# A change to a kernel

A Trainium2 kernel in raw Bass for eight cores. Each change is traced through the code before it is run; then its result is given, and at the end why.

## The inputs

From the reference program:

~~~python
D_MODEL = 1024
BATCH = 4
SEQ = 4096
DEPTH = 1
MEM_LEN = 256
RET_WIDTH = D_MODEL // 2
RET_HEADS = 4
RET_DK = RET_WIDTH // RET_HEADS
RET_DV = RET_WIDTH // RET_HEADS
SB_WIDTH = D_MODEL - RET_WIDTH
SB_HEADS = 8
SB_DH = SB_WIDTH // SB_HEADS
MIX_WIDTH = RET_WIDTH + SB_WIDTH
IN_COLS = 4 * RET_WIDTH + 3 * SB_WIDTH
X_HEADS = 4
X_DH = D_MODEL // X_HEADS
D_FF = 4 * D_MODEL
CHUNK = 128
Q_BLOCK = 128
ROPE_BASE = 10000.0
EPS = 1e-6
def setup_inputs(seed: int = 0) -> dict:
    key = jax.random.key(seed)
    ks = jax.random.split(key, 20)
    def w(k, shape, fan_in):
        return jax.random.normal(k, shape, jnp.float32) * (fan_in ** -0.5)
    def gain(k, shape):
        return 1.0 + 0.02 * jax.random.normal(k, shape, jnp.float32)
    x = jax.random.normal(ks[0], (BATCH, SEQ, D_MODEL), jnp.float32)
    mem = jax.random.normal(ks[1], (BATCH, MEM_LEN, D_MODEL), jnp.float32)
    offset = jax.random.randint(ks[2], (BATCH,), 0, 1024, dtype=jnp.int32)
    positions = (offset[:, None] + jnp.arange(SEQ, dtype=jnp.int32)[None, :]).astype(jnp.int32)
    return {
        "x": x,
        "mem": mem,
        "positions": positions,
        "g_mix": gain(ks[3], (DEPTH, D_MODEL)),
        "w_in": w(ks[4], (DEPTH, D_MODEL, IN_COLS), D_MODEL),
        "ret_gn_g": gain(ks[5], (DEPTH, RET_HEADS, RET_DV)),
        "sb_q_g": gain(ks[6], (DEPTH, SB_HEADS, SB_DH)),
        "sb_k_g": gain(ks[7], (DEPTH, SB_HEADS, SB_DH)),
        "w_out": w(ks[8], (DEPTH, MIX_WIDTH, D_MODEL), MIX_WIDTH),
        "g_xattn": gain(ks[9], (DEPTH, D_MODEL)),
        "g_mem": gain(ks[10], (DEPTH, D_MODEL)),
        "w_xq": w(ks[11], (DEPTH, D_MODEL, D_MODEL), D_MODEL),
        "w_xkv": w(ks[12], (DEPTH, D_MODEL, 2 * D_MODEL), D_MODEL),
        "xq_g": gain(ks[13], (DEPTH, X_HEADS, X_DH)),
        "xk_g": gain(ks[14], (DEPTH, X_HEADS, X_DH)),
        "w_xo": w(ks[15], (DEPTH, D_MODEL, D_MODEL), D_MODEL),
        "g_mlp": gain(ks[16], (DEPTH, D_MODEL)),
        "w_up": w(ks[17], (DEPTH, D_MODEL, D_FF), D_MODEL),
        "w_down": w(ks[18], (DEPTH, D_FF, D_MODEL), D_FF),
    }
~~~

## The kernel

This version passes the check below. Parts that the changes do not touch are left out, as marked.

~~~python
import numpy as np
import ml_dtypes
from contextlib import ExitStack
import concourse.bass as bass
import concourse.mybir as mybir
from concourse.bass_utils import run_bass_kernel_spmd
F32 = mybir.dt.float32
BF16 = mybir.dt.bfloat16
I32 = mybir.dt.int32
AF = mybir.ActivationFunctionType
ALU = mybir.AluOpType
AX = mybir.AxisListType
D = 1024
SEQ = 4096
NB = 32
EPS = 1e-6
NEG = -30000.0
MAGIC = 12582912.0
G_MIX, G_XA, G_MLP, G_MEM, G_XQ, G_XK, G_GN, G_SQ, G_SK = 0, 8, 16, 24, 32, 40, 48, 52, 56
# ... lines 20 to 31 stand in the diff
        'ro': [512, 512, 384, 256, 128], 'kv': [128] * 16, 'xk': [256] * 16, 'xkn': [256, 256], 'xv': [512] * 8,
        'wo': [512] * 8, 'xq': [512] * 8, 'wx': [512] * 8, 'oft': [128] * 8, 'hft': [128] * 8, 'xst': [32] * 8,
        'xs': [256] * 4, 'pt': [128] * 4, 'xa': [512] * 2}
# ... lines 35 to 37 left out
EVEN_PIECES = ['rk', 'rv', 'sk', 'sv']
OWN_PIECES = ['rk', 'rq', 'rv', 'rg', 'sk', 'sq', 'sv']
W_COL = {'rq': 0, 'rk': 512, 'rv': 1024, 'rg': 1536, 'sq': 2048, 'sk': 2560, 'sv': 3072}
PIECE_ID = {p: i for i, p in enumerate(OWN_PIECES)}
W0_HOME = {'sk': 2, 'rk': 3, 'rv': 4, 'sv': 5, 'rg': 6, 'rq': 7, 'sq': -1}
RING = []
for T in (2, 3, 4, 5, MEMT, 6, 7):
# ... lines 45 to 51 left out
    kind, T = key[0], key[1]
# ... lines 53 to 65 left out
    for i, key in put:
# ... lines 67 to 137 left out
def with_followers(mains):
    out = []
    due = []
    for i, (key, fol) in enumerate(mains):
        out.append(key)
        due += [(i + d, n, f) for n, (d, f) in enumerate(fol)]
        now = [x for x in due if x[0] <= i]
        out += [x[2] for x in now]
        due = [x for x in due if x[0] > i]
    for x in sorted(due, key=lambda x: x[0]):
        out.append(x[2])
# ... lines 149 to 158 stand in the diff
BASE = [sum(NST[:i]) for i in range(16)]
STEPS = [(i, step) for i in range(16) for step in range(NST[i])]
TILE = [BASE[4 * o] for o in range(4)] + [len(STEPS)]
def geo(t):
    i, step = STEPS[t]
    vt, pr = GEO[i]
    kb = 4 * vt + 3 - step
    di = kb - 4 * vt
    n0 = 128 * di if di >= 0 else 0
    return i, step, vt, pr, kb, di, n0, slice(n0, 512), step == NST[i] - 1
TILES = [0, 1, 2, 3, 4, 5, MEMT, 6, 7]
NEXT = dict(zip(TILES, TILES[1:] + [None]))
WINDOWS = [
    ('open', None, [('fs', 0, 0), ('fs', 0, 1), ('fr', 0, 0), ('fr', 0, 1), ('fh', 0, 0), ('fh', 0, 1), ('ft', 0, 0), ('ft', 0, 1),
                    ('ra', 0), ('fs', 0, 2), ('fs', 0, 3), ('fr', 0, 2), ('fr', 0, 3), ('fh', 0, 2), ('fh', 0, 3), ('ft', 0, 2),
                    ('ft', 0, 3), ('rc', 0)]
# ... lines 175 to 177 left out
    ('woven', 2, with_followers(projection_mains(MEMT, 6) + projection_mains(6, 7) + projection_mains(7, None))),
    ('woven', 3, with_followers(cross_mains(2) + cross_mains(0) + cross_mains(1))),
    ('open', None, with_followers(cross_mains(3))),
# ... lines 181 to 202 stand in the diff
            if k == ('fh', 1, 1):
                res += [('ws', p) for p in ('sk', 'rk', 'rv', 'sv', 'rq', 'rg', 'sq')]
            if k == ('rq', 1, 3):
                res += [('wl', 0), ('wl', 1)]
            if k == ('sq', 1, 3):
                res.append(('wl', 2))
            if k == LAST_RING:
                res.append(('ow', 0))
            if k == ('sv', 7, 3):
# ... lines 212 to 221 left out
ALL = [k for _, _, jobs in WINDOWS for k in jobs]
JOB = {}
# ... lines 224 to 235 left out
FRONT = {k: i for i, k in enumerate([k for k in ALL if k[0] == 'fs'])}
TNORM = {k: i for i, k in enumerate([k for k in ALL if k[0] in ('sk', 'sq', 'ro', 'xk')])}
RSN = {}
NORMED = {}
# ... lines 240 to 245 left out
        NORMED[k] = len(NORMED)
# ... lines 247 to 250 left out
O_ORDER = [2, 0, 1, 3]
O_RANK = {o: i for i, o in enumerate(O_ORDER)}
def share(jobs, lo, hi):
# ... lines 254 to 257 left out
    res = []
# ... lines 259 to 289 left out
FT_BY = {FRONT[('fs',) + k[1:]]: k for k in ALL if k[0] == 'ft'}
SIG_N = SIG
HT_BY = {8 * O_RANK[k[1]] + (4 if k[0] == 'hft' else 0) + k[2]: k for k in ALL if k[0] in ('oft', 'hft')}
XSN = {k[1:]: i for i, k in enumerate([k for k in ALL if k[0] == 'xs'])}
XS_BY = {i: ('xs',) + k for k, i in XSN.items()}
PT_BY = {XSN[k[1:]]: k for k in ALL if k[0] == 'pt'}
# ... lines 296 to 302 left out
        before = [a for a, nxt in NEXT.items() if nxt == k[1]]
# ... lines 304 to 314 left out
def build_program():
# ... lines 316 to 318 left out
        return nc.dram_tensor(name, list(shape), dt, kind="ExternalInput").ap()
# ... lines 320 to 347 left out
    def sb(name, shape, dt):
        return es.enter_context(nc.sbuf_tensor('s_' + name, list(shape), dt))
    sm = {n: es.enter_context(nc.semaphore(n)) for n in SEMS}
    ps = es.enter_context(nc.psum_tensor("ps", [128, 8, 512], F32))
    def bank(b):
        return ps[:, b, :]
    def bankbf(b):
        return ps[:, b, :].bitcast(BF16)
    KV = sb("KV", [128, 32768], BF16)
    AM = sb("AM", [128, 24576], BF16)
    PR = sb("PR", [128, 47104], BF16)
    st = sb("st", [128, 128], F32)
# ... lines 360 to 373 left out
    def skT(T):
        return KV[:, T * 4096:T * 4096 + 2048].rearrange("p (g t) -> p g t", g=4)
    def svv(T):
        return KV[:, T * 4096 + 2048:(T + 1) * 4096].rearrange("p (b c) -> p b c", b=4)
# ... lines 378 to 385 stand in the diff
    AMf = AM[:, 0:16384].bitcast(F32)
    ANG, TURN, COST, SINT = [AMf[:, i * 2048:(i + 1) * 2048] for i in range(4)]
    at = [0]
    def cut(n):
        at[0] += n
        return PR[:, at[0] - n:at[0]]
    ring = [cut(4096).rearrange("p (k n) -> p k n", k=8) for _ in range(3)]
    XT = [cut(2048).bitcast(F32) for _ in range(2)]
    HB = [cut(1024) for _ in range(2)]
# ... lines 395 to 402 left out
    RAW = [cut(1024).bitcast(F32) for _ in range(3)]
    SQ = [cut(512) for _ in range(2)]
    RS = [cut(1024).bitcast(F32) for _ in range(2)]
    SIGB = cut(1024).bitcast(F32)
    Sf = cut(1024).bitcast(F32)
    Sb = cut(512)
    CSN = cut(1024).bitcast(F32).rearrange("p (a b d) -> p a b d", a=2, b=4)
    assert at[0] <= 47104, at[0]
    rkb = rkbF.rearrange("p (b c) -> p b c", b=4)
# ... lines 412 to 420 stand in the diff
    xkT = cut(2048).rearrange("p (k m) -> p k m", k=8)
    xvb = cut(2048).rearrange("p (m c) -> p m c", m=2)
    XO = [cut(2048).bitcast(F32) for _ in range(4)]
    HBO = [cut(1024) for _ in range(2)]
# ... lines 425 to 431 left out
    pb = [mixF[0][:, i * 512:(i + 1) * 512] for i in range(4)]
    PBf = [x.bitcast(F32).rearrange("p (h m) -> p h m", h=2) for x in (AM[:, 0:1024], mixF[0][:, 2048:3072])]
# ... lines 434 to 449 left out
    def w0_home(p):
# ... lines 451 to 453 left out
        return KV[:, h * 4096:(h + 1) * 4096].rearrange("p (k n) -> p k n", k=8)
    def weights(key):
        T = key[1]
        if T in (0, 1):
            return w0_home(key[0])
        return ring[slot_of(RING_AT[piece_of(key)])]
    def full(e, key):
        b, i = JOB[key]
        e.wait_ge(sm['full%d' % b], i + 1)
# ... lines 463 to 476 stand in the diff
        sp.dma_start(out=invf, in_=invfd).then_inc(sm['pi_ld'], 16)
# ... lines 478 to 483 stand in the diff
                    sp.wait_ge(sm['p_end'], 4)
                    sp_x(sp, 2, b)
            for key in jobs:
                sp_job(sp, key)
            if w in (1, 2):
                sp.wait_ge(sm['a_oc'], 4 * w)
                sp.wait_ge(sm['normed'], 1 + max(n for k, n in NORMED.items() if k[0] == 'rom' and k[1] == 2 * w - 1))
                sp.dma_start(out=mixd[w - 1], in_=mixF[w - 1]).then_inc(sm['mix_st'], 16)
            if w == 4:
                sp.wait_ge(sm['a_oc'], 16)
                sp.wait_ge(sm['hm_st'], 48)
                for o2 in range(3):
                    sp.dma_start(out=KV[:, o2 * 4096:(o2 + 1) * 4096], in_=hmd[o2]).then_inc(sm['hm_ld'], 16)
        sp.wait_ge(sm['o_end'], 4)
# ... lines 498 to 505 left out
    def sp_x(sp, o, b):
        r = O_RANK[o]
        if r:
            sp.wait_ge(sm['x2_st%d' % b], 16 * r)
            sp.wait_ge(sm['h_hb'], 8 * (r - 1) + 4 + b + 1)
        sp.dma_start(out=XO[b], in_=own_rows(o, b)).then_inc(sm['xo_ld%d' % b], 16)
    def sp_job(sp, key):
# ... lines 513 to 528 stand in the diff
            if T == 2:
                sp.wait_ge(sm['rt_st'], 32)
            else:
                freed(sp, ('rk' if T % 2 else 'rq', T - 1, 3))
            sp.dma_start(out=CSN, in_=rotd[:, :, 4 * T:4 * T + 4, :]).then_inc(sm['cs_ld'], 16)
        elif kind == 'wl':
            q = key[1]
            T, p, part = RING[q]
# ... lines 537 to 542 left out
        elif kind == 'xkst':
            sp.wait_ge(sm['normed'], NORMED[('xkm', MEMT, 3)] + 1)
# ... lines 545 to 549 left out
        elif kind == 'x2s':
# ... lines 551 to 553 left out
            sp.dma_start(out=outd[o * 512 + b * 128:o * 512 + (b + 1) * 128, :], in_=XO[b]).then_inc(sm['x2_st%d' % b], 16)
# ... lines 555 to 570 left out
    def pool_program(pool):
        me = Tick(sm['self_pool'])
        pool.memset(st[:], 0.0).then_inc(sm['pool_init'], 1)
# ... lines 574 to 582 left out
        for w, (mode, o, jobs) in enumerate(WINDOWS):
            if w == 4:
                pool.drain().then_inc(sm['p_end'], 1)
                pool.wait_ge(sm['p_end'], 4)
                pool.wait_ge(sm['xkv_st'], 32)
                pool.dma_start(out=xkT, in_=xkvd[0].rearrange("p (k m) -> p k m", k=8)).then_inc(sm['xkv_ld'], 16)
                pool.dma_start(out=xvb, in_=xkvd[1].rearrange("p (m c) -> p m c", m=2)).then_inc(sm['xkv_ld'], 16)
            if w == 5:
                pool.wait_ge(sm['a_oc'], 16)
# ... lines 592 to 598 left out
        pool.drain().then_inc(sm['o_end'], 1)
        pool.wait_ge(sm['o_end'], 4)
        mlp_down(pool, 0)
        mlp_down(pool, 1)
        for c in range(2, 8):
            pool.wait_ge(sm['f_up'], 16 * (c - 1))
# ... lines 605 to 610 stand in the diff
        for t in range(lo, hi):
# ... lines 612 to 622 stand in the diff
                           in_=w_up_v[:, 4 * h:4 * h + 4, c * 512:(c + 1) * 512]).then_inc(sm['wu_ld%d' % (c % 2)], 16)
    def mlp_down(pool, c):
        for h in range(2):
            pool.dma_start(out=WDc[c % 2][:, 2 * h:2 * h + 2, :],
                           in_=w_down_v[:, 4 * c + 2 * h:4 * c + 2 * h + 2, :]).then_inc(sm['wd_ld%d' % (c % 2)], 16)
    def pool_job(pool, key, me):
        kind, T = key[0], key[1]
        if kind in ('sk', 'sq', 'ro', 'xk'):
# ... lines 631 to 634 left out
            pool.tensor_tensor(out=SQ[n % 2], in0=RAW[n % 3], in1=RAW[n % 3], op=ALU.mult).then_inc(sm['raw_sq'], 1)
        elif kind in ('rk', 'rq'):
# ... lines 637 to 643 left out
            if kind == 'rk':
                dst, dec = rkb[:, b, :], kdec
# ... lines 646 to 649 left out
            else:
                dst, dec = rqb[b % 2], qdec
# ... lines 652 to 656 left out
            pool.tensor_tensor(out=dst.rearrange("p (h d) -> p h d", h=4), in0=tA[n % 2].rearrange("p (h d) -> p h d", h=4),
                               in1=dec[:, 4 * b:4 * b + 4].unsqueeze(2).to_broadcast([128, 4, 128]),
                               op=ALU.mult).then_inc(sm['rot_done'], 1)
# ... lines 660 to 667 left out
        elif kind == 'ow' and key[1] == 0:
            full(pool, LAST_RING)
            pool.dma_start(out=WO, in_=w_out_v).then_inc(sm['wo_ld'], 16)
        elif kind == 'ow' and key[1] == 1:
            full(pool, ('sv', 7, 3))
            pool.wait_ge(sm['rot_done'], len(ROT))
            pool.dma_start(out=WQ, in_=w_xq_v).then_inc(sm['wq_ld'], 16)
            pool.dma_start(out=WX, in_=w_xo_v).then_inc(sm['wx_ld'], 16)
        elif kind == 'wl':
            q = key[1]
            Tq, p, part = RING[q]
            if Tq == MEMT:
# ... lines 680 to 685 stand in the diff
            freed(pool, key)
            if d >= 4 or r:
                full(pool, ('xst', o, d // 2 - 2) if d >= 4 else ('xst', O_ORDER[r - 1], d // 2 + 2))
            pool.tensor_tensor(out=SQX[d % 4], in0=xqT[:, d, :], in1=xqT[:, d, :], op=ALU.mult).then_inc(sm['x_sq'], 1)
    def pe_program(pe):
        pe.wait_ge(sm['id_ld'], 32)
        pe.wait_ge(sm['pool_init'], 5)
        for w, (mode, o, jobs) in enumerate(WINDOWS):
            if mode == 'open':
                if w == 5:
                    pe.wait_ge(sm['a_x'], len(STEPS))
                    pe.wait_ge(sm['a_oc'], 16)
# ... lines 698 to 702 left out
            else:
                if w == 1:
                    for b in range(5):
                        pe.wait_ge(sm['free%d' % b], OPEN_COUNT[0][b])
                pe_sweep(pe, o, jobs)
            if w == 3:
                pe.drain().then_inc(sm['p_end'], 1)
        pe.drain().then_inc(sm['o_end'], 1)
        pe.wait_ge(sm['o_end'], 4)
# ... lines 712 to 742 left out
    def pe_job(pe, key):
        kind, T = key[0], key[1]
# ... lines 745 to 752 left out
        if kind in ('ft', 'oft', 'hft'):
# ... lines 754 to 767 left out
        elif kind in ('sk', 'sq', 'rg'):
# ... lines 769 to 779 left out
        elif kind in ('rk', 'rq', 'rv', 'sv'):
# ... lines 781 to 790 left out
        elif kind in ('skn', 'sqn', 'ron'):
# ... lines 792 to 806 left out
        elif kind == 'sc':
            h, part = key[2], key[3]
# ... lines 809 to 964 left out
        if key[1] in (0, 1):
# ... lines 966 to 970 left out
    def pe_sweep(pe, o, jobs):
        lo, hi = TILE[o], TILE[o + 1]
        T = 2 * o + 1
# ... lines 974 to 980 left out
        def scores(t):
            i, step, vt, pr, kb, di, n0, cs, last = geo(t)
            if t >= 1:
                pe.wait_ge(sm['a_E'], t)
# ... lines 985 to 991 left out
            ins.then_inc(sm['a_z'], 1)
        def within(t):
            i, step, vt, pr, kb, di, n0, cs, last = geo(t)
            pe.wait_ge(sm['a_L'], t + 1)
            if step == 0 and t:
                pe.wait_ge(sm['a_x'], t)
            for hh in range(2):
                ins = pe.matmul(bank(2 + hh)[:, cs], negU[:], Lb[t % 2][:, hh, cs], start=step == 0, stop=True, skip_group_check=True)
            ins.then_inc(sm['a_u'], 1)
        def complement(t):
            i, step, vt, pr, kb, di, n0, cs, last = geo(t)
            if last:
                return
            pe.wait_ge(sm['a_x'], t + 1)
            for hh in range(2):
                pe.matmul(bank(2 + hh)[:, cs], stri[:], Lb[t % 2][:, hh, cs], start=False, stop=True, skip_group_check=True)
        def values(t):
# ... lines 1009 to 1022 stand in the diff
        scores(lo)
        scores(lo + 1)
        for t in range(lo, hi):
# ... lines 1026 to 1036 left out
    def act_program(act):
        me = Tick(sm['self_act'])
        act.wait_ge(sm['pool_init'], 5)
        for w, (mode, o, jobs) in enumerate(WINDOWS):
            if w == 1:
                act.wait_ge(sm['const_ld'], 144)
                act.wait_ge(sm['rt_st'], 32)
# ... lines 1044 to 1048 left out
            if w == 3:
                act.drain().then_inc(sm['p_end'], 1)
        act.drain().then_inc(sm['o_end'], 1)
        act.wait_ge(sm['o_end'], 4)
        for c in range(8):
# ... lines 1054 to 1056 left out
            for n in range(16):
# ... lines 1058 to 1062 left out
                act.activation(out=Rr[g % 2], in_=bank(g % 4), func=AF.Relu).then_inc(sm['f_rel'], 1)
                act.wait_ge(sm['f_rel'], g + 1)
                act.activation(out=uTc[wb][:, j, t4 * 512:(t4 + 1) * 512], in_=Rr[g % 2], func=AF.Square).then_inc(sm['f_sq'], 1)
# ... lines 1066 to 1075 stand in the diff
                s0, ss, rs, hb = 4 * (f % 2), sm['f_ss'], sm['f_rs'], sm['f_hb']
            else:
                f = 8 * O_RANK[T] + (4 if kind == 'hfr' else 0) + key[2]
                s0, ss, rs, hb = 8 + 4 * (f % 2), sm['h_ss'], sm['h_rs'], sm['h_hb']
# ... lines 1080 to 1082 left out
            n = me.inc(act.activation(out=st[:, s0 + 1:s0 + 2], in_=st[:, s0:s0 + 1], func=AF.Ln, bias=EPS, scale=1.0 / 1024))
            act.wait_ge(me.sem, n)
            act.activation(out=st[:, s0 + 2:s0 + 3], in_=st[:, s0 + 1:s0 + 2], func=AF.Exp, scale=-0.5).then_inc(rs, 1)
        elif kind in ('skn', 'sqn', 'ron', 'xkn'):
# ... lines 1087 to 1091 left out
            if n >= 2:
                act.wait_ge(sm['normed'], n - 1)
            act.activation(out=RS[n % 2][:, 0:wd], in_=bank(b)[:, 0:wd], func=AF.Ln, bias=EPS, scale=inv).then_inc(sm['free%d' % b], 1)
            freed(act, key)
            act.activation(out=RS[n % 2][:, 0:wd], in_=RS[n % 2][:, 0:wd], func=AF.Exp, scale=-0.5).then_inc(sm['rs_done'], 1)
        elif kind == 'rgs':
            rg = ('rg',) + key[1:]
# ... lines 1099 to 1107 left out
            act.activation(out=SIGB, in_=SIGB, func=AF.Exp, scale=-1.0).then_inc(sm['sig_done'], 1)
        elif kind == 'xst':
# ... lines 1110 to 1113 left out
            if m >= 4:
                act.wait_ge(sm['x_pb'], 8 * O_RANK[o])
            act.activation(out=st[:, 32 + 4 * h:36 + 4 * h], in_=bank(b)[:, 0:4], func=AF.Ln, bias=EPS,
                           scale=1.0 / 256).then_inc(sm['free%d' % b], 1)
            freed(act, key)
            act.activation(out=st[:, 48 + 4 * h:52 + 4 * h], in_=st[:, 32 + 4 * h:36 + 4 * h], func=AF.Exp, scale=-0.5,
                           bias=lnb16[:, 0:1]).then_inc(sm['x_ls'], 1)
        elif kind == 'xe':
            o, blk, hp = key[1:]
            n = XSN[key[1:]]
            s0 = 64 + 16 * (n % 2)
            act.wait_ge(sm['x_nm'], n + 1)
            for h in range(2):
                c = 48 + 4 * (2 * hp + h) + blk
# ... lines 1128 to 1141 stand in the diff
            cs = geo(t)[7]
            act.wait_ge(sm['a_E'], t + 1)
            act.activation(out=Lb[t % 2][:, :, cs], in_=Ebuf[t % 3][:, :, cs], func=AF.Ln, bias=1.0).then_inc(sm['a_L'], 1)
# ... lines 1145 to 1154 stand in the diff
        for t in range(lo, hi):
            l_pass(t)
            for key in jc:
# ... lines 1158 to 1166 left out
        for key in jc:
            act_job(act, key, me)
    def dve_program(dve):
# ... lines 1170 to 1172 left out
        for w, (mode, o, jobs) in enumerate(WINDOWS):
# ... lines 1174 to 1178 left out
            if w == 3:
                dve.drain().then_inc(sm['p_end'], 1)
        dve.drain().then_inc(sm['o_end'], 1)
        dve.wait_ge(sm['o_end'], 4)
        dve.wait_ge(sm['y_ld'], 256)
        for g in range(256):
# ... lines 1185 to 1189 left out
            dve.tensor_tensor(out=ysl, in0=bank(4 + g % 4), in1=ysl, op=ALU.add).then_inc(sm['f_y'], 1)
# ... lines 1191 to 1193 left out
    def dve_job(dve, key, me):
        kind, T = key[0], key[1]
        b = JOB[key][0] if key in JOB else None
        free = sm['free%d' % b] if b is not None else None
        def step(ins):
            n = me.inc(ins)
            dve.wait_ge(me.sem, n)
        if kind in ('ra', 'rb'):
# ... lines 1202 to 1208 stand in the diff
                step(dve.tensor_copy(out=posf, in_=posi))
            step(dve.tensor_tensor(out=ang.rearrange("p (b d) -> p b d", b=n1 - n0),
                                   in0=posf[:, n0:n1].unsqueeze(2).to_broadcast([128, n1 - n0, 64]),
                                   in1=invf.unsqueeze(1).to_broadcast([128, n1 - n0, 64]), op=ALU.mult))
            step(dve.tensor_scalar(out=turn, in0=ang, scalar1=1.0 / TWO_PI, scalar2=MAGIC, op0=ALU.mult, op1=ALU.add))
            step(dve.tensor_scalar(out=turn, in0=turn, scalar1=MAGIC, scalar2=None, op0=ALU.subtract))
            step(dve.scalar_tensor_tensor(out=ang, in0=turn, scalar=-HI, in1=ang, op0=ALU.mult, op1=ALU.add))
# ... lines 1216 to 1242 stand in the diff
            n = 8 * O_RANK[T] + (4 if kind[0] == 'h' else 0) + blk
            s0 = 8 + 4 * (n % 2)
            if kind[2] == 's':
                dve.wait_ge(sm['x2_done'], 4 * O_RANK[T] + blk + 1) if kind == 'hfs' else freed(dve, ('wo', T, blk, 1))
                if n >= 2:
# ... lines 1248 to 1257 stand in the diff
                full(dve, prev)
            full(dve, key)
            dve_gain(dve, hT[:, :, key[2] * 128:(key[2] + 1) * 128], b, G_MEM if T == MEMT else G_MIX).then_inc(free, 1)
        elif kind in ('sk', 'sq', 'ro', 'xk'):
            n = TNORM[key]
            full(dve, key)
            if n >= 3:
                dve.wait_ge(sm['normed'], n - 2)
                dve.wait_ge(sm['raw_sq'], n - 2)
            dve.tensor_copy(out=RAW[n % 3], in_=bank(b)).then_inc(free, 1)
        elif kind in ('skm', 'sqm'):
            n = NORMED[key]
            g = key[2]
            if kind == 'skm':
                dst = skT(T)[:, g, :]
# ... lines 1273 to 1275 left out
            else:
                dst = sqT[(T // 2) % 2][:, g, :]
                if T == 1 and g == 0:
                    dve.wait_ge(sm['rt_st'], 32)
                if T >= 5 and g == 0:
                    dve.wait_ge(sm['a_z'], TILE[T // 2 - 1])
            dve.wait_ge(sm['rs_done'], n + 1)
            gc = G_SK if kind == 'skm' else G_SQ
            if kind == 'sqm':
                step(dve.tensor_scalar(out=RAW[n % 3], in0=RAW[n % 3], scalar1=gcols[:, gc + g:gc + g + 1], scalar2=0.125, op0=ALU.mult,
                                       op1=ALU.mult))
                dve.tensor_tensor(out=dst, in0=RAW[n % 3], in1=RS[n % 2], op=ALU.mult).then_inc(sm['normed'], 1)
            else:
                dve.scalar_tensor_tensor(out=dst, in0=RAW[n % 3], scalar=gcols[:, gc + g:gc + g + 1], in1=RS[n % 2], op0=ALU.mult,
                                         op1=ALU.mult).then_inc(sm['normed'], 1)
# ... lines 1291 to 1300 left out
            dve.tensor_tensor(out=mixT[o % 2][:, h, :], in0=RAW[n % 3], in1=SG[o % 2][:, h, :], op=ALU.mult).then_inc(sm['normed'], 1)
# ... lines 1302 to 1326 left out
        elif kind in ('rk', 'rq'):
# ... lines 1328 to 1371 left out
        elif kind == 'sc':
            h, part = key[2], key[3]
# ... lines 1374 to 1380 left out
            for j in js:
                wd = 512 - 128 * j
                dst = sTm[:, SC_OFF[j]:SC_OFF[j] + wd]
# ... lines 1384 to 1397 left out
        elif kind == 'wo':
            o, blk, nh = key[1:]
            full(dve, key)
            if nh == 0:
                dve.wait_ge(sm['xo_ld%d' % blk], 16 * (O_RANK[o] + 1))
            hs = slice(nh * 512, (nh + 1) * 512)
            dve.tensor_tensor(out=XO[blk][:, hs], in0=bank(b), in1=XO[blk][:, hs], op=ALU.add).then_inc(free, 1)
        elif kind == 'oft':
            o, blk = key[1:]
            full(dve, key)
            if blk == 0 and O_RANK[o]:
                dve.wait_ge(sm['hm_st'], 16 * O_RANK[o])
            dve_gain(dve, hxT[:, :, blk * 128:(blk + 1) * 128], b, G_XA).then_inc(free, 1)
        elif kind == 'xq':
# ... lines 1412 to 1415 left out
            dve.tensor_copy(out=xqT[:, d, :], in_=bank(b)).then_inc(free, 1)
        elif kind == 'xs':
            o, blk, hp = key[1:]
            n = XSN[key[1:]]
            s0 = 64 + 16 * (n % 2)
            full(dve, key)
            if n >= 2:
                dve.wait_ge(sm['x_pb'], n - 1)
            dve.tensor_copy(out=PBf[n % 2], in_=bank(b).rearrange("p (h m) -> p h m", h=2))
            dve.tensor_reduce(out=st[:, s0:s0 + 2], in_=bank(b).rearrange("p (h m) -> p h m", h=2), axis=AX.X,
                              op=ALU.max).then_inc(free, 1)
            freed(dve, key)
            dve.wait_ge(sm['x_ls'], 4 * O_RANK[o] + 2 * hp + 2)
            rq = st[:, 48:64].rearrange("p (h q) -> p h q", h=4)[:, 2 * hp:2 * hp + 2, blk]
            dve.scalar_tensor_tensor(out=st[:, s0 + 2:s0 + 4], in0=st[:, s0:s0 + 2], scalar=-1.0, in1=rq, op0=ALU.mult,
                                     op1=ALU.mult).then_inc(sm['x_nm'], 1)
        elif kind == 'xn':
# ... lines 1433 to 1443 stand in the diff
            if blk == 0:
                full(dve, ('xq', o, 7))
            dve.tensor_copy(out=pT[:, 4 * hp:4 * hp + 4, blk * 128:(blk + 1) * 128],
                            in_=bankbf(b)[:, 0:512].rearrange("p (k t) -> p k t", k=4)).then_inc(free, 1)
        elif kind == 'xa':
            o, d = key[1:]
            full(dve, key)
            dve.tensor_copy(out=xoT[:, d, :], in_=bank(b)).then_inc(free, 1)
        elif kind == 'wx':
# ... lines 1453 to 1455 left out
            if nh == 0:
                dve.wait_ge(sm['h_hb'], 8 * O_RANK[o] + blk + 1)
            ins = dve.tensor_tensor(out=XO[blk][:, hs], in0=bank(b), in1=XO[blk][:, hs], op=ALU.add)
            ins.then_inc(free, 1)
            if nh == 1:
                freed(dve, key)
                dve.tensor_copy(out=st[:, 30:31], in_=XO[blk][:, 1023:1024]).then_inc(sm['x2_done'], 1)
        elif kind == 'hft':
# ... lines 1464 to 1467 left out
            if o == 3:
                dst = hmT[:, 3, :, blk * 128:(blk + 1) * 128]
            else:
                dst = hmO[:, :, blk * 128:(blk + 1) * 128]
            dve_gain(dve, dst, b, G_MLP).then_inc(free, 1)
    def dve_sweep(dve, o, jobs, me):
        lo, hi = TILE[o], TILE[o + 1]
        def output(i):
            vt, pr = GEO[i]
            dve.wait_ge(sm['a_av'], i + 1)
            dve.tensor_copy(out=mixT[o % 2][:, 4 + pr, :], in_=bank(4)).then_inc(sm['a_oc'], 1)
        dve.wait_ge(sm['normed'], 1 + max(n for k, n in NORMED.items() if k[1] == 2 * o + 1))
        parts = share(jobs, lo, hi)
        for t in range(lo, hi):
            i, step, vt, pr, kb, di, n0, cs, last = geo(t)
            (_, ja), (_, jb), (_, jc) = parts[t - lo]
            for key in ja:
                dve_job(dve, key, me)
            if step == 0 and t > lo:
# ... lines 1487 to 1494 stand in the diff
    with nc.Block() as block:
        @block.tensor
        def _(eng):
# ... lines 1498 to 1511 left out
def _host_consts():
# ... lines 1513 to 1527 left out
    invf = (10000.0 ** (-np.arange(0, 128, 2, dtype=np.float32) / 128)).astype(np.float32)
    invf = np.broadcast_to(invf[None, :], (128, 64)).copy()
    return dict(ident=ident, negU=negU, negO=negO, cmask=cmask, tri=tri, bd64=bd64, stri=stri, kdec=kd, qdec=qd, invf=invf)
def kernel(x, mem, positions, g_mix, w_in, ret_gn_g, sb_q_g, sb_k_g, w_out, g_xattn, g_mem,
# ... lines 1532 to 1563 left out
    res = run_bass_kernel_spmd(nc, in_maps, core_ids=list(range(8)))
# ... lines 1565 to 1572 left out
~~~

## The check

Each version is built for the chip and then run in the instruction-level simulator with its race detector on. The run must end, and the outputs must be finite and agree with the reference within bounds. A version can fail by a data race, a semaphore race, a deadlock, NaN or inf, wrong values, a read of memory that it has not written, or a refusal by the build. The simulator fills memory that was never written with NaN and refuses most reads of bytes that still belong to an earlier tile.

## Change 1, to the kernel above

~~~diff
--- before.py
+++ after.py
@@ -20,12 +20,12 @@
 MEMT = 8
 SEMS = ('const_ld pi_ld id_ld pool_init w0_ld0 w0_ld1 w0_ld2 w0_ld3 w0_ld4 w0_ld5 w0_ld6 wscr_st ring_ld0 ring_ld1 ring_ld2 '
         'mring_ld0 mring_ld1 mring_ld2 '
-        'x_ld0 x_ld1 ra_ang ra_sin ra_cos rb_ang rb_sin rb_cos rt_st cs_ld '
+        'x_ld0 x_ld1 x_ld2 x_ld3 x_ld4 x_ld5 ra_ang ra_sin ra_cos rb_ang rb_sin rb_cos rt_st cs_ld '
         'full0 full1 full2 full3 full4 full5 full6 full7 free0 free1 free2 free3 free4 free5 free6 free7 '
         'f_ss f_rs f_hb raw_sq rs_done normed sig_done sg_done rot_sub rot_done s_bf16 gmul self_act self_dve self_pool xkv_st '
-        'p_end o_end a_z a_E a_L a_u a_x a_w0 a_w1 a_av a_oc mix_st mix_ld wo_ld wq_ld wx_ld xkv_ld '
+        'p_end o_end a_z a_E a_L a_u a_x a_w a_av a_oc mix_st mix_ld wo_ld wq_ld wx_ld xkv_ld '
         'xo_ld0 xo_ld1 xo_ld2 xo_ld3 x2_done x2_st0 x2_st1 x2_st2 x2_st3 hm_st hm_ld h_ss h_rs h_hb '
-        'x_sq x_ls x_mx x_nm x_p x_pb '
+        'x_sq x_ls x_nm x_p x_rc x_pb '
         'y_ld wu_ld0 wu_ld1 wd_ld0 wd_ld1 out_st f_up f_rel f_sq f_dn f_y').split()
 COLS = {'sk': [512] * 8, 'sq': [512] * 8, 'rg': [512] * 8, 'rk': [512] * 8, 'rq': [512] * 8, 'rv': [512] * 8,
         'sv': [512] * 8, 'skn': [512], 'sqn': [512], 'ron': [512], 'ft': [128] * 8, 'qk': [128] * 8,
@@ -149,10 +149,9 @@
     return out
 def with_tables(mains):
     for i, (key, fol) in enumerate(mains):
-        if key == ('rv', 1, 3):
-            fol.append((0, ('rb', 1)))
-        if key == ('rg', 1, 2):
-            fol.append((0, ('rs', 1)))
+        for n, at in enumerate((('rv', 1, 1), ('rv', 1, 3), ('rg', 1, 1))):
+            if key == at:
+                fol += [(0, ('rb', n)), (2, ('rs', n))]
     return with_followers(mains)
 GEO = [(vt, pr) for vt in (1, 3, 5, 7) for pr in range(4)]
 NST = [4 * vt + 4 for vt, pr in GEO]
@@ -181,22 +180,22 @@
 ]
 def place_loads():
     everything = [k for _, _, jobs in WINDOWS for k in jobs]
-    fronts = [k for k in everything if k[0] == 'fs']
+    FRONTS = [k for k in everything if k[0] == 'fs']
     last = {}
     for k in everything:
         if k[0] in W_COL or k[0] in ('xk', 'xv'):
             last[piece_of(k)] = k
     out = []
-    nf = 2
     for mode, o, jobs in WINDOWS:
         res = []
         for k in jobs:
             res.append(k)
             if k[0] == 'fh':
-                if nf < len(fronts):
-                    res.append(('xl',) + fronts[nf][1:])
-                nf += 1
-            if k == ('rs', 1):
+                f = FRONTS.index(('fs',) + k[1:])
+                g = f + 6 if f < 2 else f + 2
+                if (f < 2 or f >= 6) and g < len(FRONTS):
+                    res.append(('xl',) + FRONTS[g][1:])
+            if k == ('rs', 2):
                 res.append(('cl', 2))
             if k[0] in ('rq', 'rk') and k[2] == 3 and (k[0] == 'rq') == (k[1] % 2 == 1) and 2 <= k[1] < 7:
                 res.append(('cl', k[1] + 1))
@@ -378,8 +377,8 @@
     sqT = [AM[:, i * 2048:(i + 1) * 2048].rearrange("p (g t) -> p g t", g=4) for i in range(2)]
     Ebuf = [AM[:, 4096 + i * 2048:6144 + i * 2048].bitcast(F32).rearrange("p (h t) -> p h t", h=2) for i in range(3)]
     Lb = [AM[:, 10240 + i * 1024:11264 + i * 1024].rearrange("p (h t) -> p h t", h=2) for i in range(2)]
-    Xb = AM[:, 12288:14336].bitcast(F32).rearrange("p (h t) -> p h t", h=2)
-    wT = [AM[:, 14336 + i * 1024:15360 + i * 1024].rearrange("p (h t) -> p h t", h=2) for i in range(2)]
+    Xb = [AM[:, 12288 + i * 2048:14336 + i * 2048].bitcast(F32).rearrange("p (h t) -> p h t", h=2) for i in range(2)]
+    wT = [AM[:, 12288 + i * 2048:14336 + i * 2048].rearrange("p (h t) -> p h t", h=2) for i in range(2)]
     mixF = [AM[:, 16384 + i * 4096:20480 + i * 4096] for i in range(2)]
     mixT = [m.rearrange("p (k t) -> p k t", k=8) for m in mixF]
     SG = [m.bitcast(F32).rearrange("p (h t) -> p h t", h=4) for m in mixF]
@@ -412,9 +411,10 @@
     rvb = rvbF.rearrange("p (b c) -> p b c", b=4)
     xkst = rkbF.rearrange("p (k m) -> p k m", k=8)
     xvst = rvbF.rearrange("p (m c) -> p m c", m=2)
-    invf = SIGB[:, 0:64]
-    posi = SIGB[:, 64:96].bitcast(I32)
-    posf = SIGB[:, 96:128]
+    early = mixF[1].bitcast(F32)
+    invf = early[:, 0:64]
+    posi = early[:, 64:96].bitcast(I32)
+    posf = early[:, 96:128]
     SC_OFF = [0, 512, 896, 1152]
     at[0] = 0
     WO, WQ, WX = [cut(8192).rearrange("p (k n) -> p k n", k=8) for _ in range(3)]
@@ -463,14 +463,25 @@
     def freed(e, key):
         b, i = JOB[key]
         e.wait_ge(sm['free%d' % b], i + 1)
+    def x_home(f):
+        if 2 <= f < 6:
+            return KV[:, (f - 2) * 2048:(f - 1) * 2048].bitcast(F32)
+        return XT[f % 2]
+    def x_landed(e, f):
+        if f < 6:
+            e.wait_ge(sm['x_ld%d' % f], 16)
+        else:
+            e.wait_ge(sm['x_ld%d' % (f % 2)], 16 * (f // 2 - 1))
+    def copier(key):
+        return 'act' if key[1] in (0, 1) and key[0] in ('sk', 'sq', 'ro', 'rv', 'sv', 'rg') else 'dve'
     def x_rows(T, b):
         return memd[b * 128:(b + 1) * 128, :] if T == MEMT else xv[T * 512 + b * 128:T * 512 + (b + 1) * 128, :]
     def own_rows(o, b):
         r = (2 * o + 1) * 512 + b * 128
         return xv[r:r + 128, :]
     def sp_program(sp):
-        for b in range(2):
-            sp.dma_start(out=XT[b][:], in_=x_rows(0, b)).then_inc(sm['x_ld%d' % b], 16)
+        for f in range(4):
+            sp.dma_start(out=x_home(f), in_=x_rows(0, f)).then_inc(sm['x_ld%d' % f], 16)
         sp.dma_start(out=ident[:], in_=identd).then_inc(sm['id_ld'], 16)
         sp.dma_start(out=gcols[:], in_=gcols_d).then_inc(sm['id_ld'], 16)
         sp.dma_start(out=posi, in_=posd).then_inc(sm['pi_ld'], 16)
@@ -478,6 +489,8 @@
         for dst, src in ((bd64[:], bd64d), (kdec[:], kdecd), (qdec[:], qdecd), (negO[:], negOd), (tri[:], trid), (negU[:], negUd),
                          (stri[:], strid), (cmask[:], cmaskd), (dbias[:], dbiasd)):
             sp.dma_start(out=dst, in_=src).then_inc(sm['const_ld'], 16)
+        for f in (4, 5):
+            sp.dma_start(out=x_home(f), in_=x_rows(1, f - 4)).then_inc(sm['x_ld%d' % f], 16)
         for w, (mode, o, jobs) in enumerate(WINDOWS):
             if w == 4:
                 for b in range(4):
@@ -513,16 +526,16 @@
         kind = key[0]
         if kind == 'xl':
             f = FRONT[('fs',) + key[1:]]
-            sp.wait_ge(sm['f_hb'], f - 1)
+            sp.wait_ge(sm['f_hb'], f - 5 if f < 8 else f - 1)
             sp.dma_start(out=XT[f % 2][:], in_=x_rows(key[1], key[2])).then_inc(sm['x_ld%d' % (f % 2)], 16)
         elif kind == 'ws':
             p = key[1]
             sp.wait_ge(sm['w0_ld%d' % PIECE_ID[p]], 16)
             sp.dma_start(out=wscr[PIECE_ID[p]], in_=w0_home(p)).then_inc(sm['wscr_st'], 16)
-        elif kind == 'rs':
-            sp.wait_ge(sm['rb_sin'], 2)
+        elif kind == 'rs' and key[1] == 2:
+            sp.wait_ge(sm['rb_sin'], 6)
             sp.dma_start(out=rotd[:, 1, 8:NB, :], in_=SINT[:, 512:2048].rearrange("p (b d) -> p b d", b=NB - 8)).then_inc(sm['rt_st'], 16)
-            sp.wait_ge(sm['rb_cos'], 1)
+            sp.wait_ge(sm['rb_cos'], 3)
             sp.dma_start(out=rotd[:, 0, 8:NB, :], in_=COST[:, 512:2048].rearrange("p (b d) -> p b d", b=NB - 8)).then_inc(sm['rt_st'], 16)
         elif kind == 'cl':
             T = key[1]
@@ -605,6 +618,16 @@
             mlp_up(pool, c)
             pool.wait_ge(sm['f_dn'], 32 * (c - 1))
             mlp_down(pool, c)
+    def scaler(key):
+        if key[0] == 'ofh':
+            return 'pool' if key[2] < 3 else 'dve'
+        return 'pool' if key[1] != 3 else 'dve'
+    def scale_block(e, key):
+        T, blk = key[1:]
+        n = 8 * O_RANK[T] + (4 if key[0] == 'hfh' else 0) + blk
+        s0 = 8 + 4 * (n % 2)
+        e.wait_ge(sm['h_rs'], n + 1)
+        e.tensor_scalar(out=HBO[n % 2], in0=XO[blk], scalar1=st[:, s0 + 2:s0 + 3], scalar2=None, op0=ALU.mult).then_inc(sm['h_hb'], 1)
     def pool_sweep(pool, o, jobs, me):
         lo, hi = TILE[o], TILE[o + 1]
         parts = share(jobs, lo, hi)
@@ -612,11 +635,6 @@
             (_, ja), (_, jb), (_, jc) = parts[t - lo]
             for key in ja + jb + jc:
                 pool_job(pool, key, me)
-    def weights_half(e, t, hh):
-        cs = geo(t)[7]
-        e.wait_ge(sm['a_x'], t + 1)
-        e.tensor_tensor(out=wT[t % 2][:, hh, cs], in0=Ebuf[t % 3][:, hh, cs], in1=Xb[:, hh, cs],
-                        op=ALU.mult).then_inc(sm['a_w%d' % hh], 1)
     def mlp_up(pool, c):
         for h in range(2):
             pool.dma_start(out=WUc[c % 2][:, 4 * h:4 * h + 4, :],
@@ -680,6 +698,16 @@
                 full(pool, LAST_OF[RING[q - 3]])
                 c = (0 if p == 'xk' else 1024) + part * 512
                 pool.dma_start(out=ring[slot_of(q)], in_=w_xkv_v[:, :, c:c + 512]).then_inc(sm['mring_ld%d' % slot_of(q)], 16)
+        elif kind in ('ofh', 'hfh') and scaler(key) == 'pool':
+            scale_block(pool, key)
+        elif kind == 'xn':
+            n = XSN[key[1:]]
+            s0 = 64 + 16 * (n % 2)
+            pool.wait_ge(sm['x_rc'], n + 1)
+            if n >= 4:
+                full(pool, PT_BY[n - 4])
+            pool.tensor_tensor(out=pb[n % 4].rearrange("p (h m) -> p h m", h=2), in0=PBf[n % 2],
+                               in1=st[:, s0 + 6:s0 + 8].unsqueeze(2).to_broadcast([128, 2, 256]), op=ALU.mult).then_inc(sm['x_pb'], 1)
         elif kind == 'xq':
             o, d = key[1], key[2]
             r = O_RANK[o]
@@ -1009,14 +1037,14 @@
             i, step, vt, pr, kb, di, n0, cs, last = geo(t)
             if step == 0 and i:
                 pe.wait_ge(sm['a_oc'], i)
+            pe.wait_ge(sm['a_w'], t + 1)
             for hh in range(2):
                 c0 = pr * 128 + 64 * hh
-                pe.wait_ge(sm['a_w%d' % hh], t + 1)
                 ins = pe.matmul(bank(4)[64 * hh:64 * hh + 64, cs], svv(kb // 4)[:, kb % 4, c0:c0 + 64], wT[t % 2][:, hh, cs],
                                 start=step == 0, stop=True, skip_group_check=True)
             if last:
                 ins.then_inc(sm['a_av'], 1)
-        pe.wait_ge(sm['normed'], 1 + max(n for k, n in NORMED.items() if k[1] == T))
+        pe.wait_ge(sm['normed'], 1 + max(n for k, n in NORMED.items() if k[1] == T and k[0] in ('skm', 'sqm')))
         for i in range(4):
             freed(pe, ('sv', T, i))
         parts = share(jobs, lo, hi)
@@ -1066,10 +1094,19 @@
     def act_job(act, key, me):
         kind, T = key[0], key[1]
         if kind in ('ra', 'rb'):
-            part = slice(0, 512) if kind == 'ra' else slice(512, 2048)
-            act.wait_ge(sm[kind + '_ang'], 1)
+            part = slice(0, 512) if kind == 'ra' else slice(512 + 512 * key[1], 1024 + 512 * key[1])
+            act.wait_ge(sm[kind + '_ang'], key[1] + 1)
             act.activation(out=SINT[:, part], in_=ANG[:, part], func=AF.Sin).then_inc(sm[kind + '_sin'], 1)
             act.activation(out=COST[:, part], in_=ANG[:, part], func=AF.Sin, scale=0.5).then_inc(sm[kind + '_sin'], 1)
+        elif key in JOB and copier(key) == 'act':
+            act_copy(act, key)
+        elif kind == 'fs' and T < 3:
+            f = FRONT[key]
+            x_landed(act, f)
+            if f >= 2:
+                full(act, FT_BY[f - 2])
+            act.activation(out=HB[f % 2], in_=x_home(f), func=AF.Square,
+                           accum_out=st[:, 4 * (f % 2):4 * (f % 2) + 1]).then_inc(sm['f_ss'], 1)
         elif kind in ('fr', 'ofr', 'hfr'):
             if kind == 'fr':
                 f = FRONT[('fs',) + key[1:]]
@@ -1128,14 +1165,33 @@
                 ins = act.activation(out=PBf[n % 2][:, h, :], in_=PBf[n % 2][:, h, :], func=AF.Exp, scale=st[:, c:c + 1],
                                      bias=st[:, s0 + 2 + h:s0 + 3 + h], accum_out=st[:, s0 + 4 + h:s0 + 5 + h])
             ins.then_inc(sm['x_p'], 1)
+    def act_copy(act, key):
+        kind, T = key[0], key[1]
+        b = JOB[key][0]
+        full(act, key)
+        dst = None
+        if kind in ('sk', 'sq', 'ro'):
+            n = TNORM[key]
+            if n >= 3:
+                act.wait_ge(sm['normed'], n - 2)
+                act.wait_ge(sm['raw_sq'], n - 2)
+            dst = RAW[n % 3]
+        elif kind == 'rv':
+            if key[2] == 0 and T == 1:
+                full(act, ('kv', 0))
+            dst = rvb[:, key[2], :]
+        elif kind == 'sv':
+            dst = svv(T)[:, key[2], :]
+        elif kind == 'rg':
+            dst = SG[0][:, key[2], :]
+        act.activation(out=dst, in_=bank(b), func=AF.Copy).then_inc(sm['free%d' % b], 1)
     def act_sweep(act, o, jobs, me):
         lo, hi = TILE[o], TILE[o + 1]
         def e_pass(t):
             i, step, vt, pr, kb, di, n0, cs, last = geo(t)
             act.wait_ge(sm['a_z'], t + 1)
             if t >= 3:
-                act.wait_ge(sm['a_w0'], t - 2)
-                act.wait_ge(sm['a_w1'], t - 2)
+                act.wait_ge(sm['a_w'], t - 2)
             kw = {'bias': dbias[:, 0:1]} if kb < 4 else {}
             act.activation(out=Ebuf[t % 3][:, :, cs], in_=ps[:, 0:2, cs], func=AF.Exp, **kw).then_inc(sm['a_E'], 1)
         def l_pass(t):
@@ -1145,10 +1201,7 @@
         def x_pass(t):
             cs = geo(t)[7]
             act.wait_ge(sm['a_u'], t + 1)
-            if t >= 1:
-                act.wait_ge(sm['a_w0'], t)
-                act.wait_ge(sm['a_w1'], t)
-            act.activation(out=Xb[:, :, cs], in_=ps[:, 2:4, cs], func=AF.Exp).then_inc(sm['a_x'], 1)
+            act.activation(out=Xb[t % 2][:, :, cs], in_=ps[:, 2:4, cs], func=AF.Exp).then_inc(sm['a_x'], 1)
         parts = share(jobs, lo, hi)
         e_pass(lo)
         jc = []
@@ -1202,7 +1255,9 @@
             TWO_PI = 2.0 * np.pi
             HI = 6.28125
             PI = float(np.float32(3.1415925))
-            part, n0, n1 = (slice(0, 512), 0, 8) if kind == 'ra' else (slice(512, 2048), 8, NB)
+            n0 = 0 if kind == 'ra' else 8 + 8 * key[1]
+            n1 = n0 + 8
+            part = slice(64 * n0, 64 * n1)
             ang, turn = ANG[:, part], TURN[:, part]
             if kind == 'ra':
                 dve.wait_ge(sm['pi_ld'], 32)
@@ -1216,27 +1271,31 @@
             step(dve.scalar_tensor_tensor(out=ang, in0=turn, scalar=-float(TWO_PI - HI), in1=ang, op0=ALU.mult, op1=ALU.add))
             dve.tensor_scalar(out=ang, in0=ang, scalar1=PI, scalar2=-PI, op0=ALU.min, op1=ALU.max).then_inc(sm[kind + '_ang'], 1)
         elif kind in ('rc', 'rs'):
-            part, ab = (slice(0, 512), 'ra') if kind == 'rc' else (slice(512, 2048), 'rb')
-            dve.wait_ge(sm[ab + '_sin'], 2)
+            part, ab = (slice(0, 512), 'ra') if kind == 'rc' else (slice(512 + 512 * key[1], 1024 + 512 * key[1]), 'rb')
+            dve.wait_ge(sm[ab + '_sin'], 2 * key[1] + 2)
             step(dve.scalar_tensor_tensor(out=COST[:, part], in0=COST[:, part], scalar=-2.0, in1=COST[:, part], op0=ALU.mult,
                                           op1=ALU.mult))
             dve.tensor_scalar(out=COST[:, part], in0=COST[:, part], scalar1=1.0, scalar2=None, op0=ALU.add).then_inc(sm[ab + '_cos'], 1)
-            dve.wait_ge(sm[ab + '_cos'], 1)
             if kind == 'rc':
+                dve.wait_ge(sm[ab + '_cos'], 1)
                 dve.wait_ge(sm['const_ld'], 144)
                 dve.tensor_tensor(out=gqk[:], in0=gcols[:, G_XQ:G_XQ + 8], in1=gcols[:, G_XK:G_XK + 8], op=ALU.mult).then_inc(sm['gmul'], 1)
+        elif key in JOB and copier(key) == 'act':
+            pass
+        elif kind == 'fs' and T < 3:
+            pass
         elif kind in ('fs', 'fh'):
             f = FRONT[('fs',) + key[1:]]
             s0 = 4 * (f % 2)
             if kind == 'fs':
-                dve.wait_ge(sm['x_ld%d' % (f % 2)], 16 * (f // 2 + 1))
+                x_landed(dve, f)
                 if f >= 2:
                     full(dve, FT_BY[f - 2])
                 dve.scalar_tensor_tensor(out=HB[f % 2], in0=XT[f % 2], scalar=1.0, in1=XT[f % 2], op0=ALU.mult, op1=ALU.mult,
                                          accum_out=st[:, s0:s0 + 1]).then_inc(sm['f_ss'], 1)
             else:
                 dve.wait_ge(sm['f_rs'], f + 1)
-                dve.tensor_scalar(out=HB[f % 2], in0=XT[f % 2], scalar1=st[:, s0 + 2:s0 + 3], scalar2=None,
+                dve.tensor_scalar(out=HB[f % 2], in0=x_home(f), scalar1=st[:, s0 + 2:s0 + 3], scalar2=None,
                                   op0=ALU.mult).then_inc(sm['f_hb'], 1)
         elif kind in ('ofs', 'hfs', 'ofh', 'hfh'):
             blk = key[2]
@@ -1248,10 +1307,8 @@
                     full(dve, HT_BY[n - 2])
                 dve.scalar_tensor_tensor(out=HBO[n % 2], in0=XO[blk], scalar=1.0, in1=XO[blk], op0=ALU.mult, op1=ALU.mult,
                                          accum_out=st[:, s0:s0 + 1]).then_inc(sm['h_ss'], 1)
-            else:
-                dve.wait_ge(sm['h_rs'], n + 1)
-                dve.tensor_scalar(out=HBO[n % 2], in0=XO[blk], scalar1=st[:, s0 + 2:s0 + 3], scalar2=None,
-                                  op0=ALU.mult).then_inc(sm['h_hb'], 1)
+            elif scaler(key) == 'dve':
+                scale_block(dve, key)
         elif kind == 'ft':
             prev = PREV_READ.get(key)
             if prev:
@@ -1433,11 +1490,7 @@
             n = XSN[key[1:]]
             s0 = 64 + 16 * (n % 2)
             dve.wait_ge(sm['x_p'], n + 1)
-            step(dve.reciprocal(out=st[:, s0 + 6:s0 + 8], in_=st[:, s0 + 4:s0 + 6]))
-            if n >= 4:
-                full(dve, PT_BY[n - 4])
-            dve.tensor_tensor(out=pb[n % 4].rearrange("p (h m) -> p h m", h=2), in0=PBf[n % 2],
-                              in1=st[:, s0 + 6:s0 + 8].unsqueeze(2).to_broadcast([128, 2, 256]), op=ALU.mult).then_inc(sm['x_pb'], 1)
+            dve.reciprocal(out=st[:, s0 + 6:s0 + 8], in_=st[:, s0 + 4:s0 + 6]).then_inc(sm['x_rc'], 1)
         elif kind == 'pt':
             o, blk, hp = key[1:]
             full(dve, key)
@@ -1487,8 +1540,11 @@
                 output(i - 1)
             for key in jb:
                 dve_job(dve, key, me)
-            weights_half(dve, t, 0)
-            weights_half(dve, t, 1)
+            dve.wait_ge(sm['a_x'], t + 1)
+            for hh in range(2):
+                ins = dve.tensor_tensor(out=wT[t % 2][:, hh, cs], in0=Ebuf[t % 3][:, hh, cs], in1=Xb[t % 2][:, hh, cs],
+                                        op=ALU.mult)
+            ins.then_inc(sm['a_w'], 1)
             for key in jc:
                 dve_job(dve, key, me)
         output(4 * o + 3)
~~~

### Trace

**1. The hunks.**
- SEMS: adds x_ld2..5, `a_w` and `x_rc`; drops a_w0, a_w1 and x_mx.
- `with_tables`: rb/rs become three pairs; `place_loads` moves xl and cl 2.
- AM: `Xb` is doubled and `wT` is laid over it. `invf`, `posi`, `posf` move from SIGB to mixF[1].
- x blocks 2..5 land in KV[0:8192].
- PE sweep: `values` waits once on a_w, and the normed wait is narrowed.
- ACT takes `fs` for T<3 and the PSUM copies of sk, sq, ro, rv, sv and rg for T 0 and 1.
- Pool takes the `xn` product and most `ofh`/`hfh` scalings; DVE loses these.

**2. Xb and wT.** Both start at 12288 + 2048i and end at 16384, below mixF. Xb half hh element c is at byte 2048hh + 4c. wT has 1024 bf16 per half, so its element c is at 2048hh + 2c. Does the product destroy its own input? Element c writes byte 2c while input 4c is being read; a write at 2c hits input element c/2, already consumed. The halves are disjoint (0..1023 and 2048..3071 written). The Trainium skill gives `tensor_tensor` no two-port mode and fp32 inputs the 1× rate, so the stream is ascending. For n0 = 128 the write starts at 256 and the read at 512, the same direction.

**3. The removed a_w waits in `x_pass`.** x_pass(5) writes Xb[1], which holds wT of tile 3, read by values(3). It waits `a_u` ≥ 6, from within(5). Does PE issue values(3) before within(5)? The loop body is left out. In the version before, DVE wrote wT[t % 2] after `a_x` ≥ t+1 alone, and that increment followed the same `a_u` wait; the dropped a_w count told ACT only of DVE products, never of PE reads. So the same PE order already had to hold. values(3) itself waits `a_w` ≥ 4, which covers DVE's reads of Xb[1]. For t = lo and lo+1 the region held SINT, and `act.wait_ge(sm['rt_st'], 32)` precedes sweep 0.

**4. a_w.** DVE writes both halves and increments on the second; its queue is strict FIFO, and the passing `xs` code signals two writes by the later one too. One engine increments. e_pass(3) waits 1, so Ebuf[0] has been read.

**5. x loads.** f=0,1 go to XT; f=2..5 to KV 0, 2048, 4096, 6144. W0_HOME starts at slot 2, column 8192, so no listed KV weight home is hit. f=6 waits f_hb ≥ 1 and f=7 waits 2; f=8 waits 7. x_landed(6) waits x_ld0 ≥ 32, x_landed(8) waits 48: first, second and third loads. Are KV blocks overwritten early? svv(0) is x_home(3), written by ACT's sv copy after `full(act, key)`; those matmuls need the transposes of fh(0,3), for which PE's earlier sk matmuls wait. skT(1) is x_home(4), written by DVE after its own fh(1,0) and behind its `rs_done` wait.

**6. ACT `fs`.** Square with accum_out fills st[0] or st[4], and fr waits f_ss. HB[f % 2] is guarded by `full(act, FT_BY[f - 2])`, which also means fh(f-2) has read its scale in st. f_ss now has two incrementers: ACT through f=11, then DVE. DVE runs fh 11 (wait f_rs ≥ 12) in an earlier tile's jobs, so its first increment follows ACT's twelfth.

**7. ACT copies.** RAW reuse repeats `normed` ≥ n-2 and `raw_sq` ≥ n-2. The free counters stay ordered, because the next job in a bank starts after the previous release. rvb for T=1 waits `full(act, ('kv', 0))`. Could ACT block on its own later work? DVE formerly made the same normed wait in job order, so the norm followers of n-3 stand earlier in the list. The old DVE bodies for rv and rg are left out.

**8. Tables.** rb n covers 512+512n to 1024+512n; n=2 ends at 2048. rb_sin reaches 6 and rb_cos 3, which SP awaits before two stores giving rt_st 32. Does sqm(1,0), waiting rt_st 32, come before rs 2? rs 2 falls two mains after rg(1,1), no later than rg(1,3). The old rs followed rg(1,2) and had to precede sqm(1,0); the exact main order is left out, but a sq group after rg satisfies it. posf now lives in mixF[1], unused by T=1, whose SG is SG[0]. The home of 'sq' (-1) is left out; `('wl', 2)` after ('sq',1,3) points to a ring slot.

**9. PE normed.** Scores need skT and sqT, both in the narrowed maximum. Banks in window 1 are covered by OPEN_COUNT, and DVE keeps its wide wait before overwriting SG with outputs.

**10. Pool `xn`.** It waits x_rc ≥ n+1; DVE's reciprocal waits x_p. PBf[n % 2] is rewritten by xs n+2 after x_pb ≥ n+1, now Pool's increment, which also protects st[s0+6]. pb[n % 4] waits PT n-4. All operands are SBUF, so Pool's lack of PSUM access does not matter.

**11. h_hb with two incrementers.** Pool does ofh 0,1,2 and DVE ofh 3. Can DVE's increment overtake Pool's third, letting oft 2's wait of 3 pass early? DVE's direct waits give only h_rs 4, and ofs 3 waits oft 1 through HT_BY[n-2]. That alone does not order Pool's ofh 2. What closes it is DVE's `full(dve, key)` in oft 2, if that entry precedes ofh 3 in the list. The follower distances in cross_mains are left out; blocks are two mains apart, so with the same distances for every block a transpose trailing its scaling by up to two mains comes first. This stays open but is not shown to fail. DVE 3 to Pool 4 is ordered: hfh 0 waits h_rs from DVE's hfs 0, which comes after ofh 3.

**12. XO under Pool reads.** wx waits h_hb ≥ 8r+blk+1 before writing XO, and sp_x waits 8(r-1)+4+b+1 before reloading. Both formerly easy waits now carry the order. HBO reuse goes through HT_BY n-2, after Pool's increment.

**13. Weighing.** No printed line gives a certain fault. The riskiest memory access is x_pass over wT, closed by `act.wait_ge(sm['a_u'], t + 1)` with PE's in-order queue. The leading doubt is a semaphore race on h_hb, depending on an unseen list order. The forecast is a pass.

Verdict before the run: it passes the check (chance of passing: 69 in 100).

### Result

The version passed the check. It also gave the right result on a Trainium2 chip.

## Why change 1 passed

A near version failed with a data race:

~~~text
RaceCondition: Single-core race (core 0)
READ(s_PR) without proper synchronization with prior op WRITE(s_PR) which is Activation instruction #57, but this READ is only synchronized with Activation instructions through #54.
Prior Instruction I-11650 : ACT Activation out=[dt.float32@s_PR_set+21632:[[23552, 128], [1, 512]]] in=[dt.float32@s_AM_set+8192:[[12288, 128], [1, 512]], 0, -1, 0] func=ActivationFunctionType.Exp  update:S[self_act]++1
[cut]
~~~

From that version to this one:

~~~diff
--- before.py
+++ after.py
@@ -412,7 +412,8 @@
     xkst = rkbF.rearrange("p (k m) -> p k m", k=8)
     xvst = rvbF.rearrange("p (m c) -> p m c", m=2)
-    invf = SIGB[:, 0:64]
-    posi = SIGB[:, 64:96].bitcast(I32)
-    posf = SIGB[:, 96:128]
+    early = mixF[1].bitcast(F32)
+    invf = early[:, 0:64]
+    posi = early[:, 64:96].bitcast(I32)
+    posf = early[:, 96:128]
     SC_OFF = [0, 512, 896, 1152]
     at[0] = 0
~~~

The weakest place is where `posf` and `invf` live while the `rb` part of the angle tables is built in three parts. `with_tables` now hangs ('rb', 2) on ('rg', 1, 1), so DVE still reads `posf[:, n0:n1]` and `invf` after the first gate group of T = 1.

By then ACT may run `rgs`, which writes SIGB. The near version kept both tables in SIGB[:, 0:128], and its message fits. The writer is an ACT Exp with `update:S[self_act]++1`, reading s_AM at fp32 8192, which is column 16384, SG[0]. It writes 512 fp32 at s_PR 21632, column 43264. SIGB, Sf, Sb and CSN take 3584 from there, ending at 46848, within 47104. The reader is cut from the message, but the repair moves only `invf`, `posi` and `posf`, and after the `ra` job their printed reads are in DVE's `rb`. That read was synchronized only through Activation #54, while the write is #57.

`early = mixF[1].bitcast(F32)` closes it. Those bytes start at AM column 20480, beyond the tables (0 to 16384) and SG[0] (16384 to 20480). T = 1 uses SG[0], and ACT's `rg` copy writes only SG[0]. In the starting kernel a single `rb` followed ('rv', 1, 3), likely ahead of every `rgs`; those lines are left out.

The deciding rule comes from the message: a read must be synchronized with the prior write of its bytes.

The trace in hindsight. The forecast was right, but step 8 only brushes the deciding point: "posf now lives in mixF[1], unused by T=1, whose SG is SG[0]". It gives the reason the new home is safe, yet never asks what the later `rb` would have met in SIGB, and step 13 ranks x_pass over `wT` as the riskiest access instead.

Step 5 rests on unseen PE lines for "those matmuls need the transposes of fh(0,3)". Step 7's follower order, step 8's place of rs 2 before sqm(1,0), and step 3's loop order are likewise unprinted. Step 11's open doubt over Pool's and DVE's `h_hb` increments is settled for the checker: no semaphore race was reported. The run on the chip gave the right result.

To carry over. When a job is split and its parts are moved later in the job list, check every input it still reads for scratch space that another engine reuses in the added interval, here `posf` and `invf` against the `rgs` write of SIGB.
